# A change to a kernel

A Trainium2 kernel in Tile for eight cores. Each change is traced through the code before it is run; then its result is given, and at the end why.

## The inputs

From the reference program:

~~~python
D_MODEL = 1024
BATCH = 1
SEQ = 2048
DEPTH = 1
CHUNK = 64
Q_BLOCK = 128
DIFF_HEADS = 4
DIFF_HEAD_DIM = 64
DIFF_V_DIM = 2 * DIFF_HEAD_DIM
DIFF_WIDTH = DIFF_HEADS * DIFF_V_DIM
RET_HEADS = 4
RET_KEY_DIM = 64
RET_V_DIM = 128
RET_WIDTH = RET_HEADS * RET_V_DIM
MIX_WIDTH = DIFF_WIDTH + RET_WIDTH
D_FF = 2816
CONV_WIDTH = 3
EPS = 1e-6
IN_SPLIT = (DIFF_HEADS * 2 * DIFF_HEAD_DIM, DIFF_HEADS * 2 * DIFF_HEAD_DIM, DIFF_WIDTH,
            RET_HEADS * RET_KEY_DIM, RET_HEADS * RET_KEY_DIM, RET_WIDTH, RET_WIDTH)
IN_WIDTH = sum(IN_SPLIT)
kernel_name = "hymba_style_diffattn_retention_convffn"
_first_inputs = setup_float32
_narrow_inputs = setup_float32
~~~

The reference program's inputs, by name, type and shape, before any split over the cores:

~~~text
x: bfloat16 [1, 2048, 1024]
norm_mix_g: bfloat16 [1, 1024]
w_in: bfloat16 [1, 1024, 3072]
lambda_q1: bfloat16 [1, 64]
lambda_k1: bfloat16 [1, 64]
lambda_q2: bfloat16 [1, 64]
lambda_k2: bfloat16 [1, 64]
diff_subln_g: bfloat16 [1, 128]
ret_gn_g: bfloat16 [1, 512]
w_out: bfloat16 [1, 1024, 1024]
norm_ffn_g: bfloat16 [1, 1024]
w_up: bfloat16 [1, 1024, 5632]
conv_w: bfloat16 [1, 3, 2816]
conv_b: bfloat16 [1, 2816]
w_down: bfloat16 [1, 2816, 1024]
final_norm_g: bfloat16 [1024]
~~~

## The kernel

This version passes the check below. Parts that the changes do not touch are left out, as marked.

~~~python
import numpy as np
import concourse.bass as bass
import concourse.tile as tile
from concourse import mybir
from concourse.libnrt import PhysicalAddress, get_dma_mask_from_physical, logical_to_physical_core_id
from concourse.masks import make_identity
BF = mybir.dt.bfloat16
F32 = mybir.dt.float32
F16 = mybir.dt.float16
ACT = mybir.ActivationFunctionType
ALU = mybir.AluOpType
AX = mybir.AxisListType
GROUPS = [list(range(8))]
EPS = 1e-6
D = 1024
NF = 22
def input_shard_spec():
    return {}
def _tables():
    lg = np.log1p(-np.exp2(-5.0 - np.arange(4)))
    n = np.arange(128)
    same = (n[:, None] // 64) <= (n[None, :] // 64)
    intra = np.stack([np.exp(lg[h] * np.abs(n[:, None] - n[None, :])) * same for h in range(4)], 1)
    head = lambda hp: 2 * hp + (n // 64)
    rqdec = np.stack([np.exp(lg[head(hp)][:, None] * (n[None, :] + 1.0)) for hp in range(2)], 1)
    rkdec = np.exp(lg[None, :] * (127.0 - n[:, None]))
    g128 = np.stack([np.exp(lg[head(hp)] * 128.0) for hp in range(2)], 1)
    ret = np.concatenate([intra.reshape(128, -1), rqdec.reshape(128, -1), rkdec, g128], 1)
    dist = np.zeros((8, 128, 2, 8, 128), np.float64)
    i = n[:, None]
    j = n[None, :]
    for c in range(8):
        for tab, qb in enumerate((c, 8 + c)):
            for r in range(8):
                qp = 128 * qb + i
                kp = 128 * r + j
                ok = (kp // 64) <= (qp // 64)
                dist[c, :, tab, r, :] = np.where(ok, -np.abs(qp - kp), -1.0e30)
    lin = dist[:, :, 1].reshape(1024, 1024).astype(np.float16)
    msk = dist[:, :, 0].reshape(1024, 1024).astype(np.float32)
    return ret.astype(np.float32), lin, msk
def kernel(tc, ins, outs):
    nc = tc.nc
    out = outs[0]
    ret_np, lin_np, msk_np = _tables()
    ret_d = nc.inline_tensor(ret_np, name="ret_tab")
    lin_d = nc.inline_tensor(lin_np, name="lin_tab")
    msk_d = nc.inline_tensor(msk_np, name="msk_tab")
    x_d = ins["x"][0]
    win_d = ins["w_in"][0].rearrange("(k p) n -> p k n", p=128)
    wout_d = ins["w_out"][0].rearrange("(k p) n -> p k n", p=128)
    wup_d = ins["w_up"][0].rearrange("(k p) n -> p k n", p=128)
    wdn_d = ins["w_down"][0].rearrange("(k p) n -> p k n", p=128)
    from contextlib import ExitStack
    with ExitStack() as es:
        cp = es.enter_context(tc.tile_pool(name="const", bufs=1))
        sp = es.enter_context(tc.tile_pool(name="small", bufs=3))
        ar = es.enter_context(tc.tile_pool(name="arena", bufs=1))
        pa = es.enter_context(tc.tile_pool(name="psum", bufs=1, space=bass.MemoryType.PSUM))
        KB = 1024
        SLOT = [32 * KB + 8 * KB * i for i in range(10)]
        R1 = 112 * KB
        AT = R1 + 35 * KB
        G_OFF = [0, 16 * KB]
        def at_(shape, dt, name, off):
            return ar.tile(shape, dt, name=name, tag=name, offset=off)
        def bank(name, b, shape, dt=F32):
            return pa.tile(shape, dt, name=f"{name}{b}", tag=f"{name}{b}", offset=b * 2048)
        ops = []
        class Op:
            pass
        def op(eng, dur, prio, deps, fn, acq=(), rel=(), lat=0.1):
            x = Op()
            x.eng = (eng,) if isinstance(eng, str) else eng
            x.dur = dur if isinstance(dur, dict) else {e: dur for e in x.eng}
            x.prio, x.deps, x.fn, x.acq, x.rel, x.lat = prio, [d for d in deps if d is not None], fn, acq, rel, lat
            x.n = len(ops)
            x.done = None
            ops.append(x)
            return x
        xr = [cp.tile([128, D], BF, name=f"xr{t}") for t in range(2)]
        for arm in tc.SwitchCoreId([mybir.EngineType.SP], n=128):
            me = arm.logical % 8
            for t in range(2):
                nc.sync.dma_start(out=xr[t][:], in_=x_d[1024 * t + 128 * me:1024 * t + 128 * me + 128, :])
        spid = nc.sync.partition_id()
        vpid = nc.vector.partition_id()
        def dep(a, b, cls):
            tc.add_manual_dep(a.ins, b.ins.name, mybir.DependencyInfo(cls, mybir.DependencyReason.DATA), reason="issue order")
        def after(a, b):
            dep(a, b, mybir.DependencyClass.Sync)
        hist = []
        trig = [None]
        def big(dst, src):
            d = nc.sync.dma_start(out=dst, in_=src)
            if len(hist) >= 2:
                after(d, hist[-2])
            hist.append(d)
            if trig[0] is not None:
                after(d, trig[0])
                trig[0] = None
            return d
        W = {}
        def wload(nm, src, off):
            W[nm] = at_(list(src.shape), BF, "w_" + nm, off)
            return big(W[nm][:], src)
        vg = cp.tile([16, 128], BF, name="vg")
        nc.scalar.dma_start(out=vg[0:8, :], in_=ins["norm_mix_g"][0].rearrange("(k p) -> k p", p=128))
        nc.scalar.dma_start(out=vg[8:16, :], in_=ins["norm_ffn_g"][0].rearrange("(k p) -> k p", p=128))
        mhalf = cp.tile([128, 8], F32, name="mhalf")
        nc.gpsimd.memset(mhalf[:], -0.5)
        warm = cp.tile([128, 8], F32, name="warm")
        nc.scalar.activation(warm[:], mhalf[:], ACT.Exp)
        ident = cp.tile([128, 128], BF, name="ident")
        make_identity(nc, ident[:])
        vec = cp.tile([128, 128], BF, name="vec")
        OFF = {"dq": 0, "dk": 512, "dv": 1024, "rqk": 1536, "rv": 2048, "rg": 2560}
        wsrc = lambda nm: win_d[:, :, OFF[nm]:OFF[nm] + 512]
        for i, nm in enumerate(("dk", "dv", "dq")):
            wload(nm, wsrc(nm), SLOT[i])
        msk = cp.tile([128, 1024], F32, name="msk")
        lin = cp.tile([128, 1024], F16, name="lin")
        big(msk[:], msk_d[bass.ds(spid * 128, 128), :])
        dist = {(0, 0): msk[:], (1, 0): lin[:], (1, 1): msk[:]}
        rett = at_([128, 774], F32, "rett", R1)
        rgn = at_([128, 512], BF, "rgn", R1 + 3104)
        lamt = cp.tile([128, 4, 64], BF, name="lamt")
        gN = cp.tile([128, 16], F32, name="gN")
        pt = bank("tr", 6, [128, 1024], BF)
        nc.tensor.transpose(pt[:, 0:16], vg[:], ident[0:16, 0:16])
        nc.vector.tensor_copy(gN[:], pt[:, 0:16])
        lastpe = []
        def inorder(i):
            if lastpe is not None:
                if lastpe:
                    dep(i, lastpe[-1], mybir.DependencyClass.NoSync)
                lastpe.append(i)
        def busy_pe(n):
            z = bank("z", 4, [128, 512])
            for i in range(n):
                inorder(nc.tensor.matmul(z[:, 0:128], lhsT=ident[:], rhs=ident[:], start=True, stop=True))
        busy_pe(21)
        prev = []
        def rsqrt(src, n, eps, tag):
            v = sp.tile([128, 8], F32, name="v", tag="rv" + tag)
            first = nc.gpsimd.tensor_scalar(v[:, 0:n], src, eps, None, ALU.add)
            if prev and tag == "a":
                dep(first, prev[-1], mybir.DependencyClass.NoSync)
            r = sp.tile([128, 8], F32, name="r", tag="rr" + tag)
            prev.append(nc.gpsimd.tensor_tensor(r[:, 0:n], v[:, 0:n], mhalf[:, 0:n], ALU.pow))
            return r
        def transpose8(src, n=8, b=6):
            tr = bank("tr", b, [128, 1024], BF)
            for k in range(n):
                inorder(nc.tensor.transpose(tr[:, k * 128:(k + 1) * 128], src(k), ident[:]))
            return tr
        def gained(dst, tr, g_cols):
            nc.vector.tensor_tensor(dst, tr[:].rearrange("p (k q) -> p k q", k=8),
                                    g_cols.unsqueeze(2).broadcast_to([128, 8, 128]), ALU.mult)
        qT = cp.tile([128, 4, 256], BF, name="qT")
        gate = cp.tile([128, 2, 512], BF, name="gate")
        oT = [cp.tile([128, 8, 128], BF, name=f"oT{t}") for t in range(2)]
        G = [at_([128, 8, 1024], BF, f"G{t}", G_OFF[t]) for t in range(2)]
        o = R1 + 3104 + 1024
        def r1(shape, dt, name, nbytes, off=None):
            nonlocal o
            if off is None:
                off = o
                o += nbytes
            return at_(shape, dt, name, off)
        intra = rett[:, 0:512]
        rqdec = rett[:, 512:768].rearrange("p (h q) -> p h q", h=2)
        rkdec = rett[:, 768:772]
        g128 = rett[:, 772:774]
        hT = r1([128, 8, 256], BF, "hT", 4096)
        hoff = o
        hrow = [r1([128, D], BF, f"hrow{t}", 2048) for t in range(2)]
        koff = o
        kvm = [r1([128, 1024], BF, f"kvm{t}", 2048) for t in range(2)]
        rk = r1([128, 2, 256], BF, "rk", 1024)
        rks = r1([128, 2, 256], BF, "rks", 1024)
        rkT = r1([128, 2, 256], BF, "rkT", 1024)
        rv = r1([128, 2, 512], BF, "rv", 2048)
        stm = r1([128, 8, 64], BF, "stm", 1024)
        rcv = r1([128, 8, 64], BF, "rcv", 1024)
        cin = r1([128, 512], F32, "cin", 2048)
        dtab = r1([128, 512], F32, "dtab", 2048)
        sc = r1([128, 512], F32, "sc", 2048)
        sd = r1([128, 8, 64], BF, "sd", 1024)
        ssel = r1([128, 8, 64], BF, "ssel", 1024)
        th = r1([128, 512], BF, "th", 1024)
        hg = r1([128, 512], BF, "hg", 1024)
        assert o <= AT, o - R1
        for t in range(2):
            ss = sp.tile([128, 1], F32, name="ss", tag="ssa")
            if t == 0:
                nc.scalar.activation(hrow[t][:], xr[t][:], ACT.Square, scale=1.0 / 32, accum_out=ss[:])
            else:
                nc.vector.tensor_tensor_reduce(hrow[t][:], xr[t][:], xr[t][:], 1.0 / D, 0.0, ALU.mult, ALU.add, accum_out=ss[:])
            r = rsqrt(ss[:], 1, EPS, "a")
            sm = nc.vector.tensor_scalar_mul(hrow[t][:], xr[t][:], r[:, 0:1])
            tr2 = transpose8(lambda k: hrow[t][:, (k + 5) * 128:(k + 6) * 128], 3, b=2 + t)
            tr = transpose8(lambda k: hrow[t][:, k * 128:(k + 1) * 128], 5, b=6 + t)
            for k in range(5, 8):
                nc.scalar.mul(hT[:, k, t * 128:(t + 1) * 128], tr2[:, (k - 5) * 128:(k - 4) * 128], gN[:, k:k + 1])
            nc.vector.tensor_tensor(hT[:, 0:5, t * 128:(t + 1) * 128], tr[:, 0:640].rearrange("p (k q) -> p k q", k=5),
                                    gN[:, 0:5].unsqueeze(2).broadcast_to([128, 5, 128]), ALU.mult)
        busy_pe(3)
        lastpe = None
        def late(d):
            after(d, sm)
        rqp = r1([128, 4, 256], BF, "rqp", 0, hoff)
        rqd = r1([128, 4, 256], BF, "rqd", 0, hoff + 2048)
        late(nc.gpsimd.memset(vec[:], 0.0))
        for i, k in enumerate(("lambda_q1", "lambda_k1", "lambda_q2", "lambda_k2")):
            late(nc.gpsimd.dma_start(out=lamt[:, i, :], in_=ins[k][0].partition_broadcast(128)))
        late(nc.gpsimd.dma_start(out=hg[:], in_=ins["ret_gn_g"][0].partition_broadcast(128)))
        nc.gpsimd.tensor_scalar_mul(rgn[:], hg[:], 0.5)
        late(nc.sync.dma_start(out=vec[16:82, :], in_=ins["conv_w"][0].rearrange("w (k p) -> (w k) p", p=128)))
        late(nc.sync.dma_start(out=vec[82:104, :], in_=ins["conv_b"][0].rearrange("(k p) -> k p", p=128)))
        late(nc.sync.dma_start(out=vec[104:105, :], in_=ins["diff_subln_g"][:, :]))
        for z in (cin, dtab, rqp):
            late(nc.gpsimd.memset(z[:], 0.0))
        cin3 = cin[:].rearrange("p (h e b) -> p h e b", h=2, e=16)
        sc3 = sc[:].rearrange("p (h e b) -> p h e b", h=2, e=16)
        PEu = 0.24
        T0 = 14.0
        have = {nm: op("DMA", 0.0, -1, [], lambda: None) for nm in ("hT0", "hT1", "dk", "dv", "dq", "msk")}
        for nm, tm in (("hT0", 14.5), ("hT1", 15.5), ("dk", 15.0), ("dv", 18.2), ("dq", 21.5), ("msk", 23.5)):
            have[nm].done = tm
        V = {}
        def loader(nm, src, off, dur, prio, deps):
            have[nm] = op("DMA", dur, prio, deps, lambda: wload(nm, src, off), lat=2.0)
        def mmt(b):
            return bank("mm", b, [128, 512])
        def rows_mm(p, w, t, c0=0, n=512):
            for k in range(8):
                nc.tensor.matmul(p[:, 0:n], lhsT=hT[:, k, t * 128:(t + 1) * 128], rhs=w[:, k, c0:c0 + n],
                                 start=(k == 0), stop=(k == 7))
        def proj(key, nm, prio, t, deps=(), c0=0, n=512):
            def fn(b):
                V[key] = mmt(b["mm"])
                rows_mm(V[key], W[nm], t, c0, n)
            return op("PE", 8 * PEu * n / 512, prio, [have[nm], have[f"hT{t}"], *deps], fn, acq=("mm",))
        kvop = [None, None]
        kvpe = [None, None]
        kvc_ = [None, None]
        for t in range(2):
            def fdk(b, t=t):
                V["dk", t] = p = mmt(b["mm"])
                for h in range(4):
                    for k in range(8):
                        nc.tensor.matmul(p[:, h * 128:(h + 1) * 128], lhsT=W["dk"][:, k, h * 128:(h + 1) * 128],
                                         rhs=hT[:, k, t * 128:(t + 1) * 128], start=(k == 0), stop=(k == 7))
            e1 = op("PE", 2.0, t, [have["dk"], have[f"hT{t}"]], fdk, acq=("mm",))
            c1 = op("ACT", 0.5, t, [e1], lambda t=t: nc.scalar.copy(kvm[t][:, 0:512], V["dk", t][:]), rel=((e1, "mm"),))
            e2 = proj(("dv", t), "dv", t, t)
            kvpe[t] = e2
            def fdv(t=t):
                V["kvc", t] = nc.vector.tensor_copy(kvm[t][:, 512:1024], V["dv", t][:])
            c2 = op("DVE", 0.6, t, [e2], fdv, rel=((e2, "mm"),))
            def fkv(t=t):
                with tc.collective(replica_groups=GROUPS, shared_outs=[G[t][:]], sems=1, stream=f"kv{t}") as cc:
                    cc.remote_dma_broadcast_einops(G[t][:], kvm[t][:], remote_sem=cc.sems[0], repeat="R p f -> S p R f")
                    cc.wait_inc(cc.sems[0], 16, acquire=[G[t][:]], expected_ns=7000)
            kvc_[t] = [c1, c2]
            kvop[t] = op("DMA", 5.9, t + 2, [c1, c2], fkv, lat=1.5)
        loader("rqk", wsrc("rqk"), SLOT[3], 3.2, 2.1, kvc_[0])
        def frett():
            after(nc.sync.dma_start(out=rett[:], in_=ret_d[:, :]), V["kvc", 0])
            for hp in range(2):
                nc.gpsimd.tensor_scalar(dtab[:].rearrange("p (h e b) -> p h e b", h=2, e=16)[:, hp, :, 1:16],
                                        cin3[:, hp, :, 1:16], g128[:, hp:hp + 1], None, ALU.add)
        have["rett"] = op("DMA", 1.2, 2.0, kvc_[0], frett, lat=2.0)
        loader("rv", wsrc("rv"), SLOT[4], 3.2, 2.2, kvc_[0])
        loader("rg", wsrc("rg"), SLOT[5], 3.2, 3.1, kvc_[1])
        have["lin"] = op("DMA", 0.8, 3.05, kvc_[1], lambda: big(lin[:], lin_d[bass.ds(spid * 128, 128), :]), lat=2.0)
        rkop, rqop = [], []
        for t in range(2):
            e = proj(("rk", t), "rqk", 4, t, c0=256, n=256)
            c = op("ACT", 0.26, 4, [e], lambda t=t: nc.scalar.copy(rk[:, t, :], V["rk", t][:, 0:256]))
            def frks(t=t):
                p = V["rk", t]
                nc.vector.tensor_tensor(
                    rks[:, t, :].rearrange("p (h d) -> p h d", h=4), p[:, 0:256].rearrange("p (h d) -> p h d", h=4),
                    rkdec.unsqueeze(2).broadcast_to([128, 4, 64]), ALU.mult)
            c2 = op("DVE", 0.34, 4, [e, c, have["rett"]], frks, rel=((e, "mm"),))
            rkop.append((c, c2))
        def frq(b):
            V["rq"] = p = mmt(b["mm"])
            for hp in range(2):
                for k in range(8):
                    nc.tensor.matmul(p[:, hp * 256:(hp + 1) * 256], lhsT=W["rqk"][:, k, hp * 128:(hp + 1) * 128],
                                     rhs=hT[:, k, :], start=(k == 0), stop=(k == 7))
        rqe = op("PE", 2.0, 6, [have["rqk"], have["hT1"]], frq, acq=("mm",))
        def frqp():
            for hp in range(2):
                for a in range(2):
                    sl = slice(64 * a, 64 * a + 64)
                    nc.scalar.mul(rqp[sl, 2 * hp + a, :], V["rq"][sl, hp * 256:(hp + 1) * 256], 0.125)
        def frqd():
            nc.gpsimd.tensor_tensor(
                rqd[:].rearrange("p (h a) (t q) -> p h (a t) q", a=2, t=2), rqp[:].rearrange("p (h a) (t q) -> p h (a t) q", a=2, t=2),
                rqdec.unsqueeze(2).broadcast_to([128, 2, 4, 128]), ALU.mult)
        rq1 = op("ACT", 1.04, 5, [rqe], frqp, rel=((rqe, "mm"),))
        rq2 = op("POOL", 2.2, 5, [rq1, have["rett"]], frqd)
        dqop = []
        for hh in range(2):
            def fdq(b, hh=hh):
                V["dq", hh] = p = mmt(b["mm"])
                for h in (2 * hh, 2 * hh + 1):
                    for k in range(8):
                        nc.tensor.matmul(p[:, (h % 2) * 256:(h % 2 + 1) * 256], lhsT=W["dq"][:, k, h * 128:(h + 1) * 128],
                                         rhs=hT[:, k, :], start=(k == 0), stop=(k == 7))
            def fdqc(hh=hh):
                for h in (2 * hh, 2 * hh + 1):
                    nc.scalar.mul(qT[:, h, :], V["dq", hh][:, (h % 2) * 256:(h % 2 + 1) * 256], 0.125 * 2.0 ** (2 * (h + 1)))
            e = op("PE", 2.0, 3 + 3 * hh, [have["dq"], have["hT1"]], fdq, acq=("mm",))
            dqop.append(op("ACT", 0.6, 3 + 3 * hh, [e], fdqc, rel=((e, "mm"),)))
        def frkT(b):
            V["rkT"] = tr = bank("tr", 6, [128, 1024], BF)
            for t in range(2):
                for hp in range(2):
                    nc.tensor.transpose(tr[:, (hp * 2 + t) * 128:(hp * 2 + t + 1) * 128],
                                        rk[:, t, hp * 128:(hp + 1) * 128], ident[:])
# ... lines 326 to 336 left out
            def fst(b, t=t):
                V["st", t] = p = mmt(b["mm"])
                for hp in range(2):
                    nc.tensor.matmul(p[:, hp * 256:(hp + 1) * 256], lhsT=rks[:, t, hp * 128:(hp + 1) * 128],
                                     rhs=rv[:, t, hp * 256:(hp + 1) * 256], start=True, stop=True)
# ... lines 342 to 344 left out
            c2 = op("DVE", 0.35, 6, [e, c], lambda t=t: nc.vector.tensor_copy(stm5[64:128, :, t, :, :], p5(t)[64:128, :, :, 1, :]),
                    rel=((e, "mm"),))
            stop_ += [c, c2]
        def exch(dst, src):
            with tc.collective(replica_groups=GROUPS, shared_outs=[dst[:]], sems=1, stream="st") as cc:
                inc = cc.remote_dma_broadcast_einops(dst[:], src[:], remote_sem=cc.sems[0], rearrange="R p S f -> S p R f")
                trig[0] = cc.last_trigger
                cc.wait_inc(cc.sems[0], inc, acquire=[dst[:]], expected_ns=2000)
        x1 = op("DMA", 0.4, 0, stop_, lambda: exch(rcv, stm), lat=2.0)
        rcv5 = rcv[:].rearrange("p r (t h e) -> p r t h e", t=2, h=2)
        def fcin():
            nc.scalar.copy(cin3[:, :, :, 1:9], rcv5[:, :, 0, :, :].rearrange("p r h e -> p h e r"))
            nc.scalar.copy(cin3[:, :, :, 9:16], rcv5[:, 0:7, 1, :, :].rearrange("p r h e -> p h e r"))
        x2 = op("ACT", 0.7, 0, [x1], fcin)
        x3_ = op("DVE", 1.12, 0, [x2], lambda: nc.vector.tensor_tensor_scan(sc[:], dtab[:], cin[:], 0.0, ALU.mult, ALU.add))
        sd5 = sd[:].rearrange("p s (t h e) -> p s t h e", t=2, h=2)
        def fsd():
            for t in range(2):
                nc.scalar.copy(sd5[:, :, t, :, :].rearrange("p s h e -> p h e s"), sc3[:, :, :, 8 * t:8 * t + 8])
        x4 = op("ACT", 0.7, 0, [x3_], fsd)
        x5 = op("DMA", 0.4, 0, [x4], lambda: exch(ssel, sd), lat=2.0)
        ssel5 = ssel[:].rearrange("p r (t h e) -> p r t h e", t=2, h=2)
        vT = cp.tile([128, 128], F32, name="vT")
        gsub = cp.tile([128, 1], F32, name="gsub")
        lprod = cp.tile([128, 2, 64], F32, name="lprod")
        lsum = cp.tile([128, 2], F32, name="lsum")
        lexp = cp.tile([128, 2], F32, name="lexp")
        neglam = cp.tile([128, 1], F32, name="neglam")
        def fvT(b):
            V["vT"] = bank("tr", 6, [128, 1024], BF)
            nc.tensor.transpose(V["vT"][:, 0:128], vec[:], ident[:])
        def fvT2():
            nc.vector.tensor_copy(vT[:], V["vT"][:, 0:128])
            nc.vector.tensor_scalar_mul(gsub[:], vT[:, 104:105], 0.8)
            nc.vector.tensor_tensor(lprod[:], lamt[:, 0::2, :], lamt[:, 1::2, :], ALU.mult)
            nc.vector.reduce_sum(lsum[:], lprod[:], AX.X)
        have["vec"] = op("DMA", 0, -1, [], lambda: None)
        have["vec"].done = 25.0
        e = op("PE", 0.1, 5, [have["vec"]], fvT, acq=("tr",))
        e = op("DVE", 0.7, 5, [e], fvT2, rel=((e, "tr"),))
        e = op("ACT", 0.1, 5, [e], lambda: nc.scalar.activation(lexp[:], lsum[:], ACT.Exp))
        lamop = op("DVE", 0.1, 5, [e], lambda: nc.vector.tensor_scalar(
            neglam[:], lexp[:, 1:2], lexp[:, 0:1], -0.2, ALU.subtract, ALU.add))
        FT = [(0, 4), (4, 8), (8, 12), (12, 16), (16, 20), (20, 22)]
        HB = 2816
        bsrc = lambda i: wup_d[:, :, HB + FT[i][0] * 128:HB + FT[i][1] * 128]
        asrc = lambda i: wup_d[:, :, FT[i][0] * 128:FT[i][1] * 128]
        aob = cp.tile([128, 4, 128], BF, name="aob")
        expop = []
        def attention(t, P0):
            osb = {}
            ss = sp.tile([128, 4], F32, name="ass", tag="ass")
            l0s = sp.tile([128, 4], F32, name="l0s", tag="l0s")
            nch = t + 1
            last = []
            for h in range(4):
# ... lines 401 to 403 left out
                def alloc(h=h, st=st):
                    st["L"] = sp.tile([128, 2, 2], F32, name="L", tag="L")
                    st["Mx"] = sp.tile([128, 2, 2], F32, name="Mx", tag="Mx")
                    st["negm"] = sp.tile([128, 2], F32, name="negm", tag="negm")
                    st["Lt"] = sp.tile([128, 2], F32, name="Lt", tag="Lt")
                    st["cf"] = sp.tile([128, 2], F32, name="cf", tag="cf")
                ttr = {}
                for ch in range(nch):
                    def fqk(b, ch=ch, h=h, st=st):
                        if ch == 0:
                            alloc(h, st)
                        for comp in range(2):
                            st["s", comp, ch] = bank("s", 2 + 2 * b["s%d" % comp], [128, 1024])
                        for n in range(2):
                            for comp in range(2):
                                sl = slice(64 * comp, 64 * comp + 64)
                                nc.tensor.matmul(st["s", comp, ch][:, n * 512:(n + 1) * 512],
                                                 lhsT=qT[sl, h, t * 128:(t + 1) * 128],
                                                 rhs=G[ch][sl, 4 * n:4 * n + 4, h * 128:(h + 1) * 128],
                                                 start=True, stop=True)
                    e = op("PE", 0.7, pr - 0.5, [kvop[ch], dqop[h // 2]], fqk, acq=("s0", "s1"))
                    for comp in range(2):
                        def fttr(b, comp=comp, ch=ch, st=st, slope=slope):
                            st["S", comp, ch] = at_([128, 1024], F32, f"S{b['S']}", AT + 4 * KB * b["S"])
                            nc.vector.tensor_tensor_reduce(
                                st["S", comp, ch][:], st["s", comp, ch][:], dist[t, ch], slope, -3.0e38, ALU.add, ALU.max,
                                accum_out=st["Mx"][:, comp, ch:ch + 1])
                            if ch == nch - 1:
                                if nch == 2:
                                    nc.vector.tensor_reduce(st["negm"][:, comp:comp + 1], st["Mx"][:, comp, :], AX.X, ALU.max, negate=True)
                                else:
                                    nc.vector.tensor_scalar_mul(st["negm"][:, comp:comp + 1], st["Mx"][:, comp, 0:1], -1.0)
                        ttr[comp, ch] = op("DVE", 1.16, pr, [e, have["msk"] if t == 0 or ch == 1 else have["lin"]], fttr, acq=("S",),
                                           rel=((e, "s%d" % comp),))
                ex = {}
                for comp in range(2):
                    for ch in range(nch):
                        def fex(b, comp=comp, ch=ch, st=st):
                            st["P", comp, ch] = at_([128, 1024], BF, f"P{b['P']}", AT + 16 * KB + 2 * KB * b["P"])
                            nc.scalar.activation(st["P", comp, ch][:], st["S", comp, ch][:], ACT.Exp,
                                                 bias=st["negm"][:, comp:comp + 1], accum_out=st["L"][:, comp, ch:ch + 1])
# ... lines 445 to 447 left out
                def fcf(h=h, st=st):
                    if nch == 2:
                        nc.vector.tensor_tensor(st["Lt"][:], st["L"][:, :, 0], st["L"][:, :, 1], ALU.add)
                        l0, l1 = st["Lt"][:, 0:1], st["Lt"][:, 1:2]
                    else:
                        l0, l1 = st["L"][:, 0, 0:1], st["L"][:, 1, 0:1]
                    nc.vector.reciprocal(st["cf"][:, 0:1], l1)
                    nc.vector.scalar_tensor_tensor(st["cf"][:, 1:2], l0, st["cf"][:, 0:1], neglam[:], ALU.mult, ALU.mult)
                    nc.vector.scalar_tensor_tensor(l0s[:, h:h + 1], l0, EPS, l0, ALU.mult, ALU.mult)
                cfo = op("DVE", 0.4, pr - 0.2, list(ex.values()) + [lamop], fcf)
                av = None
                for ch in range(nch):
                    pool = t == 1 and ch == 0
                    def fcs(ch=ch, st=st):
                        nc.vector.tensor_scalar_mul(st["P", 1, ch][:], st["P", 1, ch][:], st["cf"][:, 1:2])
                    def fcomb(ch=ch, st=st, eng=nc.gpsimd if pool else nc.vector):
                        eng.tensor_tensor(st["P", 0, ch][:], st["P", 0, ch][:], st["P", 1, ch][:], ALU.add)
                    cb = op("DVE", 0.4, pr - 0.2, [cfo], fcs)
                    cb = op("POOL" if pool else "DVE", 2.15 if pool else 0.62, pr - 0.2, [cb], fcomb, rel=((ex[1, ch], "P"),))
                    def ftr(b, ch=ch, st=st):
                        st["tr", ch] = transpose8(lambda j: st["P", 0, ch][:, j * 128:(j + 1) * 128])
                    te = op("PE", 0.7, pr - 0.4, [cb], ftr, acq=("tr",), rel=((ex[0, ch], "P"),))
                    def fev(b, eng, ch=ch, st=st):
                        st["at", ch] = at_([128, 1024], BF, f"at{b['at']}", AT + 30 * KB + 2 * KB * b["at"])
                        (nc.scalar.copy if eng == "ACT" else nc.vector.tensor_copy)(st["at", ch][:], st["tr", ch][:])
                    ev = op(("ACT", "DVE"), {"ACT": 0.9, "DVE": 0.6}, pr - 0.3, [te], fev, acq=("at",), rel=((te, "tr"),))
                    def fav(b, ch=ch, h=h, st=st):
                        if ch == 0:
                            st["o"] = bank("o", 7, [128, 512])
                        for j in range(8):
                            nc.tensor.matmul(st["o"][:, 0:128], lhsT=st["at", ch][:, j * 128:(j + 1) * 128],
                                             rhs=G[ch][:, j, 512 + h * 128:512 + (h + 1) * 128],
                                             start=(ch == 0 and j == 0), stop=(ch == nch - 1 and j == 7))
# ... lines 481 to 483 left out
                def fos(h=h, st=st):
                    if "t" not in osb:
                        osb["t"] = at_([128, 4, 128], F32, "osb", AT + 34 * KB)
                    nc.scalar.copy(osb["t"][:, h, :], st["o"][:, 0:128])
                    junk = sp.tile([128, 128], BF, name="jk", tag="jk", bufs=1)
                    nc.scalar.activation(junk[:], osb["t"][:, h, :], ACT.Square, scale=128.0 ** -0.5, accum_out=ss[:, h:h + 1])
                hd = op("ACT", 0.45, pr - 0.3, [av], fos, rel=((av0, "o"),))
                def f1p(h=h, st=st):
                    st["r"] = sp.tile([128, 1], F32, name="ar", tag="ar")
                    nc.gpsimd.tensor_tensor(st["r"][:], ss[:, h:h + 1], l0s[:, h:h + 1], ALU.add)
                    nc.gpsimd.tensor_tensor(st["r"][:], st["r"][:], mhalf[:, 0:1], ALU.pow)
                e = op("POOL", 0.7, pr, [hd], f1p, lat=0.2)
                last.append(op("DVE", 0.2, pr - 0.4, [e], lambda h=h, st=st: nc.vector.tensor_scalar_mul(
                    aob[:, h, :], osb["t"][:, h, :], st["r"][:, 0:1])))
# ... lines 498 to 500 left out
                def f2(b, q=q):
                    V["ao", t, q] = transpose8(lambda h: aob[:, 2 * q + h, :], 2)
# ... lines 503 to 506 left out
            endop = op("ACT", 0.0, pr, outs_, lambda: None)
            return endop
        def retention_out(t, P0, tail):
            rge = proj(("rg", t), "rg", P0, t)
            c = op("ACT", 0.48, P0, [rge] + tail, lambda: nc.scalar.activation(th[:], V["rg", t][:], ACT.Tanh, scale=0.5))
            def fg():
                nc.vector.scalar_tensor_tensor(gate[:, t, :], th[:], 1.0, V["rg", t][:], ALU.add, ALU.mult)
            go = op("DVE", 0.6, P0, [c], fg, rel=((rge, "mm"),))
            go = op("POOL", 1.2, P0, [go], lambda: nc.gpsimd.tensor_tensor(gate[:, t, :], gate[:, t, :], rgn[:], ALU.mult))
            def fs(b):
                V["rs", t] = p = mmt(b["mm"])
                for h in range(4):
                    nc.tensor.matmul(p[:, h * 128:(h + 1) * 128], lhsT=rkT[:, h // 2, t * 128:(t + 1) * 128],
                                     rhs=rqp[:, h, t * 128:(t + 1) * 128], start=True, stop=True)
            e = op("PE", 0.4, P0, [rkTop, rq1], fs, acq=("mm",))
            pc = op("DVE", 0.6, P0, [e, have["rett"]], lambda: nc.vector.tensor_tensor(prt[:, t, :], V["rs", t][:], intra, ALU.mult),
                    rel=((e, "mm"),))
            def fpv(b):
                V["ro", t] = p = mmt(b["mm"])
                for h in range(4):
                    nc.tensor.matmul(p[:, h * 128:(h + 1) * 128], lhsT=prt[:, t, h * 128:(h + 1) * 128],
                                     rhs=rv[:, t, h * 128:(h + 1) * 128], start=True, stop=False)
                    nc.tensor.matmul(p[:, h * 128:(h + 1) * 128], lhsT=rqd[:, h, t * 128:(t + 1) * 128],
                                     rhs=ssel5[:, :, t, h // 2, :], start=False, stop=True)
            e = op("PE", 0.9, P0, [pc, x5, rq2], fpv, acq=("mm",))
            mv = sp.tile([128, 4, 2], F32, name="mv", tag="mv")
            def fbn():
                for h in range(4):
                    st = sp.tile([128, 6], F32, name="st", tag="st")
                    nc.vector.bn_stats(st[:], V["ro", t][:, h * 128:(h + 1) * 128])
                    nc.vector.bn_aggr(mv[:, h, :], st[:])
            c = op("DVE", 1.1, P0, [e], fbn)
            def fr():
                V["rr", t] = rsqrt(mv[:, :, 1], 4, EPS, "g")
                V["rm", t] = sp.tile([128, 4], F32, name="rm", tag="rm")
            pw = op("POOL", 1.3, P0, [c], fr)
            pw = op("DVE", 0.1, P0, [pw], lambda: nc.vector.scalar_tensor_tensor(
                V["rm", t][:], mv[:, :, 0], -1.0, V["rr", t][:, 0:4], ALU.mult, ALU.mult))
            def fo():
                for h in range(4):
                    nc.scalar.activation(rob[:, h, :], V["ro", t][:, h * 128:(h + 1) * 128], ACT.Identity,
                                         bias=V["rm", t][:, h:h + 1], scale=V["rr", t][:, h:h + 1])
            c = op("ACT", 1.16, P0, [pw, lz] + tail, fo, rel=((e, "mm"),))
            c = op("DVE", 0.36, P0, [c, go], lambda: nc.vector.tensor_tensor(
                rob[:].rearrange("p h e -> p (h e)"), rob[:].rearrange("p h e -> p (h e)"), gate[:, t, :], ALU.mult))
            def ft(b):
                V["rt", t] = transpose8(lambda h: rob[:, h, :], 4)
            e = op("PE", 0.45, P0, [c], ft, acq=("tr",))
            return op(("ACT", "DVE"), {"ACT": 0.5, "DVE": 0.4}, P0, [e],
                      lambda eng: (nc.scalar.copy if eng == "ACT" else nc.vector.tensor_copy)(
                          oT[t][:, 4:8, :].rearrange("p a b -> p (a b)"), V["rt", t][:, 0:512]), rel=((e, "tr"),))
        attA = attention(0, 10)
        rob = None
        prt = at_([128, 2, 512], BF, "prt", AT + 28 * KB)
        lazy = {}
        def fl():
            nonlocal rob
            rob = r1([128, 4, 128], BF, "rob", 0, koff)
# ... lines 565 to 567 left out
        for i in range(2):
            loader(f"wo{i}", wout_d[:, 4 * i:4 * i + 4, :], SLOT[6 + i], 3.2, 4 + i * 0.1, kvc_[1])
        bslot = [SLOT[8], SLOT[9], SLOT[0], SLOT[1], SLOT[2], SLOT[3]]
        freed = {2: kvpe[1], 3: kvpe[1], 4: dqop[1], 5: rqe}
        for i in range(6):
            loader(f"b{i}", bsrc(i), bslot[i], 3.2 if i < 5 else 1.6, 5 + i * 0.1, [freed.get(i)] + kvc_[1])
        loader("a0", asrc(0), SLOT[4], 3.2, 6.0, [rvop[1]])
        loader("a5", asrc(5), SLOT[3] + 4096, 1.6, 6.1, [rqe])
        loader("a1", asrc(1), SLOT[5], 3.2, 6.2, [retB])
        loader("a2", asrc(2), R1, 3.2, 6.3, [retB])
        loader("a3", asrc(3), R1 + 8 * KB, 3.2, 6.4, [retB])
        F = {}
        FW = NF * 128
        def falloc():
            nonlocal o
            o = R1 + 16 * KB
            F["h2T"] = [r1([128, 8, 130], BF, f"h2T{t}", 2080) for t in range(2)]
            F["foff"] = o
            F["hrow2"] = r1([128, D], BF, "hrow2", 2048)
            F["halo"] = [r1([128, 9, 16], BF, f"halo{t}", 288) for t in range(2)]
            F["halm"] = [r1([128, 16], BF, f"halm{t}", 32) for t in range(2)]
            F["bt"] = [r1([128, FW], BF, "bt0", 5632), None]
            F["ct"] = [r1([128, FW], BF, "ct0", 5632), None]
            assert o <= AT, o - R1
            nc.gpsimd.memset(F["halo"][0][:, 0, :], 0.0)
        fal = op("POOL", 0.05, 13, [retB], falloc)
        def out_proj(t, P0, deps):
            xs = []
            for n in range(2):
                def fm(b, n=n):
                    V["op", t, n] = p = mmt(b["mm"])
                    for k in range(8):
                        kk = (k + 4) % 8
                        nc.tensor.matmul(p[:], lhsT=oT[t][:, kk, :], rhs=W[f"wo{kk // 4}"][:, kk % 4, n * 512:(n + 1) * 512],
                                         start=(k == 0), stop=(k == 7))
                e = op("PE", 2.0, P0, deps + [have["wo0"], have["wo1"]], fm, acq=("mm",))
                xs.append(op("DVE", 0.6, P0, [e], lambda n=n: nc.vector.tensor_tensor(
                    xr[t][:, n * 512:(n + 1) * 512], V["op", t, n][:], xr[t][:, n * 512:(n + 1) * 512], ALU.add), rel=((e, "mm"),)))
            ss = sp.tile([128, 1], F32, name="ss", tag="ssb")
            e = op("ACT", 1.04, P0, xs + [fal], lambda: nc.scalar.activation(F["hrow2"][:], xr[t][:], ACT.Square, scale=1.0 / 32, accum_out=ss[:]))
            def fr():
                V["nr", t] = rsqrt(ss[:], 1, EPS, "b")
            e = op("POOL", 0.8, P0, [e], fr)
            e = op("DVE", 0.4, P0, [e], lambda: nc.vector.tensor_scalar_mul(F["hrow2"][:], xr[t][:], V["nr", t][:, 0:1]))
            def ft(b):
                V["nt", t] = transpose8(lambda k: F["hrow2"][:, k * 128:(k + 1) * 128])
            e = op("PE", 0.7, P0, [e], ft, acq=("tr",))
            def fg():
                gained(F["h2T"][t][:, :, 2:130], V["nt", t], gN[:, 8:16])
                nc.vector.tensor_copy(F["halm"][t][:].rearrange("p (k q) -> p k q", k=8), F["h2T"][t][:, :, 128:130])
            hb = op("DVE", 1.25, P0, [e], fg, rel=((e, "tr"),))
            def fx():
                dst = F["halo"][t][:, 1:9, :]
                with tc.collective(replica_groups=GROUPS, shared_outs=[dst], sems=1, stream=f"halo{t}") as cc:
                    cc.remote_dma_broadcast_einops(dst, F["halm"][t][:], remote_sem=cc.sems[0], repeat="R p f -> S p R f")
                    trig[0] = cc.last_trigger
                    cc.wait_inc(cc.sems[0], 16, acquire=[dst], expected_ns=2000)
            e = op("DMA", 0.1, 0, [hb], fx, lat=2.2)
            def fh():
                if t == 1:
                    nc.vector.tensor_copy(F["halo"][1][:, 0, :], F["halo"][0][:, 8, :])
                nc.vector.tensor_copy(F["h2T"][t][:, :, 0:2],
                                      F["halo"][t][:, bass.ds(vpid, 1), :].rearrange("p o (k q) -> p (o k) q", k=8))
            return hb, op("DVE", 0.15, P0, [e], fh)
        def ffn(t, P0, hb, ha, extra):
            bops, aops = [], []
            for i in range(6):
                f0, f1 = FT[i]
                def fb(b, i=i, f0=f0, f1=f1):
                    V["fb", t, i] = p = mmt(b["mm"])
                    for f in range(f0, f1):
                        for k in range(8):
                            nc.tensor.matmul(p[:, (f - f0) * 128:(f - f0 + 1) * 128],
                                             lhsT=W[f"b{i}"][:, k, (f - f0) * 128:(f - f0 + 1) * 128],
                                             rhs=F["h2T"][t][:, k, 2:130], start=(k == 0), stop=(k == 7))
                e = op("PE", 0.53 * (f1 - f0), P0 + 0.1 * i, [hb, have[f"b{i}"]] + extra, fb, acq=("mm",))
                n = (f1 - f0) * 128
                bops.append(op(("ACT", "DVE"), {"ACT": n / 512 * 0.4 + 0.15, "DVE": n / 512 * 0.53 + 0.07}, P0, [e],
# ... lines 646 to 648 left out
            for j, i in enumerate((0, 5, 1, 2, 3, 4)):
                f0, f1 = FT[i]
                for g0, g1 in ((f0, f0 + 2), (f0 + 2, f1)):
                    if g0 >= g1:
                        continue
                    def fa(b, i=i, g0=g0, g1=g1, f0=f0):
                        V["fa", t, g0] = p = mmt(b["mm"])
                        for f in range(g0, g1):
                            c0 = (f - g0) * 130
                            for k in range(8):
                                nc.tensor.matmul(p[:, c0:c0 + 130], lhsT=W[f"a{i}"][:, k, (f - f0) * 128:(f - f0 + 1) * 128],
                                                 rhs=F["h2T"][t][:, k, :], start=(k == 0), stop=(k == 7))
                    e = op("PE", 0.54 * (g1 - g0), P0 + 1 + 0.1 * j, [ha, have[f"a{i}"]] + extra, fa, acq=("mm",))
                    def fci(g0=g0, g1=g1):
                        for f in range(g0, g1):
                            c0 = (f - g0) * 130
                            nc.scalar.activation(F["ct"][t][:, f * 128:(f + 1) * 128], V["fa", t, g0][:, c0 + 2:c0 + 130],
                                                 ACT.Identity, bias=vT[:, 82 + f:83 + f],
                                                 scale=vT[:, 16 + 44 + f:16 + 44 + f + 1])
                    c = op("ACT", 0.3 * (g1 - g0), P0 + 1, [e], fci)
                    def fcv(g0=g0, g1=g1):
                        for f in range(g0, g1):
                            c0 = (f - g0) * 130
                            p = V["fa", t, g0]
                            cs = F["ct"][t][:, f * 128:(f + 1) * 128]
                            nc.vector.scalar_tensor_tensor(cs, p[:, c0 + 1:c0 + 129], vT[:, 16 + 22 + f:16 + 22 + f + 1], cs, ALU.mult, ALU.add)
                            nc.vector.scalar_tensor_tensor(cs, p[:, c0:c0 + 128], vT[:, 16 + f:16 + f + 1], cs, ALU.mult, ALU.add)
                    aops.append(op("DVE", 0.53 * (g1 - g0), P0 + 1, [c], fcv, rel=((e, "mm"),)))
                    pend.setdefault(i, []).append(aops[-1])
            gl = []
            for i in (0, 5, 1, 2, 3, 4):
                f0, f1 = FT[i]
                def fge(f0=f0, f1=f1):
                    sl = F["ct"][t][:, f0 * 128:f1 * 128]
                    nc.scalar.activation(sl, sl, ACT.Gelu_apprx_tanh)
                def fgm(f0=f0, f1=f1):
                    sl = F["ct"][t][:, f0 * 128:f1 * 128]
                    nc.vector.tensor_tensor(sl, sl, F["bt"][t][:, f0 * 128:f1 * 128], ALU.mult)
                g = op("ACT", 0.2 + 0.42 * (f1 - f0) / 4, P0 + 2, pend[i] + expop, fge)
                gl.append(op("DVE", 0.35, P0 + 2, [g, bops[i]], fgm))
            return gl
        hbA, haA = out_proj(0, 14, [attA, retA])
        attB = attention(1, 20)
        hbB, haB = out_proj(1, 19, [attB, retB])
        loader("a4", asrc(4), AT, 3.2, 6.5, [attB])
        glA = ffn(0, 30, hbA, haA, [])
        def balloc():
            F["ct"][1] = at_([128, FW], BF, "ct1", AT + 8 * KB)
            F["bt"][1] = at_([128, FW], BF, "bt1", AT + 8 * KB + 5632)
        bal = op("POOL", 0.0, 1, [attB], balloc, acq=("s1", "o"))
        moreb = bal
        def ffng():
            F["fng"] = at_([128, D], BF, "fng", F["foff"])
            nc.gpsimd.dma_start(out=F["fng"][:], in_=ins["final_norm_g"][:].partition_broadcast(128))
        fgo = op("POOL", 0.5, 60, [hbB], ffng)
        glB = ffn(1, 40, hbB, haB, [bal])
        wdo = [0, 8 * KB, 16 * KB, 24 * KB, SLOT[6], AT + 8 * KB + 2 * 5632]
        for i, ((a, b), off) in enumerate(zip(FT, wdo)):
            loader(f"d{i}", wdn_d[:, a:b, :], off, 3.2 if i < 5 else 1.6, 7 + 0.1 * i, [attB] if i != 4 else [hbB])
        def down(t, P0, gl, prev):
            x3 = {}
# ... lines 710 to 714 left out
            for n in range(2):
                e = e00
                for gi, i in enumerate(order):
                    f0, f1 = FT[i]
                    def fd(b, n=n, gi=gi, f0=f0, f1=f1, i=i):
                        if n == 0 and gi == 0:
                            V["dn", t] = bank("s", 2 + 2 * b["s0"], [128, 1024])
                        for f in range(f0, f1):
                            nc.tensor.matmul(V["dn", t][:, n * 512:(n + 1) * 512], lhsT=F["ct"][t][:, f * 128:(f + 1) * 128],
                                             rhs=W[f"d{i}"][:, f - f0, n * 512:(n + 1) * 512],
                                             start=(gi == 0 and f == f0), stop=(gi == 5 and f == f1 - 1))
                    e0 = e
                    e = op("PE", 0.26 * (f1 - f0), P0 + n, [ready[i], have[f"d{i}"], e], fd,
                           acq=("s0",) if n == 0 and gi == 0 else ())
                    if n == 0 and gi == 0:
                        e00 = e
                es_.append(e)
            ss = sp.tile([128, 2], F32, name="ss2", tag="ssf")
            def fadd(n):
                if n == 0:
                    V["x3", t] = at_([128, D], F32, "x3", SLOT[7])
                    V["x3g", t] = at_([128, D], F32, "x3g", SLOT[3])
                    V["obf", t] = at_([128, D], BF, f"obf{t}", SLOT[7] + 4096 + 2048 * t)
                sl = slice(n * 512, n * 512 + 512)
                nc.vector.tensor_tensor(V["x3", t][:, sl], V["dn", t][:, sl], xr[t][:, sl], ALU.add)
            def fsq(n):
                sl = slice(n * 512, n * 512 + 512)
                nc.scalar.activation(V["obf", t][:, sl], V["x3", t][:, sl], ACT.Square, scale=1.0 / 32, accum_out=ss[:, n:n + 1])
            def fgn(n):
                sl = slice(n * 512, n * 512 + 512)
                nc.vector.tensor_tensor(V["x3g", t][:, sl], V["x3", t][:, sl], F["fng"][:, sl], ALU.mult)
            def fv0():
                V["v0", t] = sp.tile([128, 1], F32, name="fv", tag="fv")
                nc.gpsimd.tensor_scalar(V["v0", t][:], ss[:, 0:1], EPS, None, ALU.add)
# ... lines 749 to 756 left out
            def fr():
                V["fr", t] = sp.tile([128, 1], F32, name="fr", tag="fr")
                nc.gpsimd.tensor_tensor(V["v0", t][:], ss[:, 1:2], V["v0", t][:], ALU.add)
                nc.gpsimd.tensor_tensor(V["fr", t][:], V["v0", t][:], mhalf[:, 0:1], ALU.pow)
            e = op("POOL", 0.7, P0, sq, fr)
            c1 = op("DVE", 0.4, P0, [e] + sg, lambda: nc.vector.tensor_scalar_mul(
                V["obf", t][:, 0:640], V["x3g", t][:, 0:640], V["fr", t][:]))
            c = op("ACT", 0.45, P0, [e] + sg, lambda: nc.scalar.mul(
                V["obf", t][:, 640:1024], V["x3g", t][:, 640:1024], V["fr", t][:]))
            def fout():
                if t == 1:
                    return gather0()
                GO = at_([128, 8, D], BF, "GO0", SLOT[8])
                with tc.collective(replica_groups=GROUPS, shared_outs=[GO[:]], sems=1, stream=f"out{t}") as cc:
                    cc.remote_dma_broadcast_einops(GO[:], V["obf", t][:], remote_sem=cc.sems[0], repeat="R p f -> S p R f")
                    cc.wait_inc(cc.sems[0], 16, acquire=[GO[:]], expected_ns=7000)
                for q in range(4):
                    eng = nc.sync
                    eng.dma_start(out=out[0, t * 1024 + 256 * q:t * 1024 + 256 * q + 256, :].rearrange("(r p) f -> p r f", p=128),
                                  in_=GO[:, 2 * q:2 * q + 2, :])
            op("DMA", 8.0, 80 + t, [c, c1, gz] + upl, fout)
            return c
        upl = glB
        GB = {}
        def gzero():
            GB["a"] = at_([128, 4, D], BF, "GOa", SLOT[0])
            GB["b"] = [at_([128, 4, 512], BF, f"GOb{i}", SLOT[1] + 4096 * i) for i in range(2)]
            nc.gpsimd.memset(GB["a"][:], 0.0)
            for z in GB["b"]:
                nc.gpsimd.memset(z[:], 0.0)
        gz = op("POOL", 9.0, 45, glB, gzero)
        def gather0():
            obf, ga, gb = V["obf", 1], GB["a"], GB["b"]
            nbits = lambda ms: sum(bin(m).count("1") for m in ms)
            with tc.collective(replica_groups=GROUPS, shared_outs=[ga[:], gb[0][:], gb[1][:]], sems=3, stream="out1") as cc:
                for arm in tc.SwitchCoreId([mybir.EngineType.Pool], n=128):
# ... lines 793 to 796 left out
                    def send(dst, src, sem):
                        cc.remote_dma(dst, src, remote_sem=cc.sems[sem], pid=to.pnc, routing_id=to.rid, dma_engine_mask=masks[me])
# ... lines 799 to 803 left out
                    else:
                        cc.wait_entry_barrier(synchronizes=[ga[:]])
                        cc.wait_inc(cc.sems[0], nbits(masks[1:4]), acquire=[ga[:]], expected_ns=1500)
                        for i in range(2):
                            cc.wait_inc(cc.sems[1 + i], nbits(masks[4:]), acquire=[gb[i][:]], expected_ns=2500)
            nc.sync.dma_start(out=out[0, 1024:1152, :], in_=obf[:])
            nc.sync.dma_start(out=out[0, 1152:1536, :].rearrange("(r p) f -> p r f", p=128), in_=ga[:, 1:4, :])
            for i in range(2):
                nc.sync.dma_start(out=out[0, 1536:2048, 512 * i:512 * i + 512].rearrange("(r p) f -> p r f", p=128), in_=gb[i][:])
        dA = down(0, 50, glA, [])
        down(1, 60, glB, [dA])
        import heapq
        HOLD = 0.5
        free = {"mm": [0, 1], "s0": [0], "s1": [1], "tr": [0], "o": [0], "S": [0, 1, 2, 3], "P": list(range(6)), "at": [0, 1]}
        held = {}
        busy = {e: 0.0 for e in ("PE", "ACT", "DVE", "POOL", "DMA")}
        rel_at = []
        todo = [x for x in ops if x.done is None]
        order = []
        now = T0
        while todo:
# ... lines 825 to 827 left out
            for eng in busy:
# ... lines 829 to 855 left out
                busy[eng] = end
                x.done = end + x.lat
                for src, r_ in x.rel:
                    rel_at.append((end + 0.05, r_, held.pop((src.n, r_))))
# ... lines 860 to 867 left out
        ET = mybir.EngineType
# ... lines 869 to 879 left out
~~~

## The check

Each version is built for the chip and then run in the instruction-level simulator with its race detector on. The run must end, and the outputs must be finite and agree with the reference within bounds. A version can fail by a data race, a semaphore race, a deadlock, NaN or inf, wrong values, a read of memory that it has not written, or a refusal by the build. The simulator fills memory that was never written with NaN and refuses most reads of bytes that still belong to an earlier tile. Tile gives a tile its slot at its first write; tiles of one tag take their slots in the order in which the code first writes them, while other ready work may be reordered; a deadlock over slots is found when the kernel is built. The race detector takes semaphore waits and drains, with what follows from them, as order. Queue order serves between TensorE's matmuls and transposes, except in the row-tile case below; on another engine it does not order a compute instruction's write after an earlier compute instruction's read, whatever the distance. It also counts as data races, when nothing orders them, two engines on one PSUM bank and 32-partition quadrant, reads included; two matmuls from different row tiles of one tiling mode into one bank and quadrant; and two Pool instructions in which different Q7 cores both read or both write the same 16 partitions, the cores being counted from each operand's start partition. A wait on an engine's compute instruction covers its earlier compute instructions. Most reads of SBUF or PSUM bytes last written under another tensor's name are refused, padding included.

## Change 1, to the kernel above

~~~diff
--- before.py
+++ after.py
@@ -25,7 +25,8 @@
     rqdec = np.stack([np.exp(lg[head(hp)][:, None] * (n[None, :] + 1.0)) for hp in range(2)], 1)
     rkdec = np.exp(lg[None, :] * (127.0 - n[:, None]))
     g128 = np.stack([np.exp(lg[head(hp)] * 128.0) for hp in range(2)], 1)
-    ret = np.concatenate([intra.reshape(128, -1), rqdec.reshape(128, -1), rkdec, g128], 1)
+    ret = np.concatenate([intra.reshape(128, -1), rqdec.reshape(128, -1)], 1).astype(np.float16)
+    retf = np.concatenate([rkdec, g128], 1).astype(np.float32)
     dist = np.zeros((8, 128, 2, 8, 128), np.float64)
     i = n[:, None]
     j = n[None, :]
@@ -35,15 +36,16 @@
                 qp = 128 * qb + i
                 kp = 128 * r + j
                 ok = (kp // 64) <= (qp // 64)
-                dist[c, :, tab, r, :] = np.where(ok, -np.abs(qp - kp), -1.0e30)
+                dist[c, :, tab, r, :] = np.where(ok, 2048 - np.abs(qp - kp), -60000.0)
     lin = dist[:, :, 1].reshape(1024, 1024).astype(np.float16)
-    msk = dist[:, :, 0].reshape(1024, 1024).astype(np.float32)
-    return ret.astype(np.float32), lin, msk
+    msk = dist[:, :, 0].reshape(1024, 1024).astype(np.float16)
+    return ret, retf, lin, msk
 def kernel(tc, ins, outs):
     nc = tc.nc
     out = outs[0]
-    ret_np, lin_np, msk_np = _tables()
+    ret_np, retf_np, lin_np, msk_np = _tables()
     ret_d = nc.inline_tensor(ret_np, name="ret_tab")
+    retf_d = nc.inline_tensor(retf_np, name="retf_tab")
     lin_d = nc.inline_tensor(lin_np, name="lin_tab")
     msk_d = nc.inline_tensor(msk_np, name="msk_tab")
     x_d = ins["x"][0]
@@ -118,11 +120,13 @@
         wsrc = lambda nm: win_d[:, :, OFF[nm]:OFF[nm] + 512]
         for i, nm in enumerate(("dk", "dv", "dq")):
             wload(nm, wsrc(nm), SLOT[i])
+        wload("rqk", wsrc("rqk"), SLOT[3])
         msk = cp.tile([128, 1024], F32, name="msk")
+        mskh = at_([128, 1024], F16, "mskh", AT + 30 * KB)
         lin = cp.tile([128, 1024], F16, name="lin")
-        big(msk[:], msk_d[bass.ds(spid * 128, 128), :])
         dist = {(0, 0): msk[:], (1, 0): lin[:], (1, 1): msk[:]}
-        rett = at_([128, 774], F32, "rett", R1)
+        rett = at_([128, 768], F16, "rett", R1)
+        retf = at_([128, 6], F32, "retf", R1 + 1536)
         rgn = at_([128, 512], BF, "rgn", R1 + 3104)
         lamt = cp.tile([128, 4, 64], BF, name="lamt")
         gN = cp.tile([128, 16], F32, name="gN")
@@ -170,8 +174,8 @@
             return at_(shape, dt, name, off)
         intra = rett[:, 0:512]
         rqdec = rett[:, 512:768].rearrange("p (h q) -> p h q", h=2)
-        rkdec = rett[:, 768:772]
-        g128 = rett[:, 772:774]
+        rkdec = retf[:, 0:4]
+        g128 = retf[:, 4:6]
         hT = r1([128, 8, 256], BF, "hT", 4096)
         hoff = o
         hrow = [r1([128, D], BF, f"hrow{t}", 2048) for t in range(2)]
@@ -225,8 +229,8 @@
         sc3 = sc[:].rearrange("p (h e b) -> p h e b", h=2, e=16)
         PEu = 0.24
         T0 = 14.0
-        have = {nm: op("DMA", 0.0, -1, [], lambda: None) for nm in ("hT0", "hT1", "dk", "dv", "dq", "msk")}
-        for nm, tm in (("hT0", 14.5), ("hT1", 15.5), ("dk", 15.0), ("dv", 18.2), ("dq", 21.5), ("msk", 23.5)):
+        have = {nm: op("DMA", 0.0, -1, [], lambda: None) for nm in ("hT0", "hT1", "dk", "dv", "dq", "rqk")}
+        for nm, tm in (("hT0", 14.5), ("hT1", 15.5), ("dk", 15.0), ("dv", 18.2), ("dq", 21.5), ("rqk", 26.0)):
             have[nm].done = tm
         V = {}
         def loader(nm, src, off, dur, prio, deps):
@@ -265,13 +269,18 @@
                     cc.wait_inc(cc.sems[0], 16, acquire=[G[t][:]], expected_ns=7000)
             kvc_[t] = [c1, c2]
             kvop[t] = op("DMA", 5.9, t + 2, [c1, c2], fkv, lat=1.5)
-        loader("rqk", wsrc("rqk"), SLOT[3], 3.2, 2.1, kvc_[0])
+        def fmsk():
+            after(nc.sync.dma_start(out=mskh[:], in_=msk_d[bass.ds(spid * 128, 128), :]), V["kvc", 0])
+        e = op("DMA", 0.8, 2.0, kvc_[0], fmsk, lat=2.0)
+        have["msk"] = op("DVE", 1.2, 0, [e], lambda: nc.vector.scalar_tensor_tensor(
+            msk[:], mskh[:], 1.0e26, mskh[:], ALU.mult, ALU.min))
         def frett():
-            after(nc.sync.dma_start(out=rett[:], in_=ret_d[:, :]), V["kvc", 0])
+            nc.sync.dma_start(out=rett[:], in_=ret_d[:, :])
+            nc.sync.dma_start(out=retf[:], in_=retf_d[:, :])
             for hp in range(2):
                 nc.gpsimd.tensor_scalar(dtab[:].rearrange("p (h e b) -> p h e b", h=2, e=16)[:, hp, :, 1:16],
                                         cin3[:, hp, :, 1:16], g128[:, hp:hp + 1], None, ALU.add)
-        have["rett"] = op("DMA", 1.2, 2.0, kvc_[0], frett, lat=2.0)
+        have["rett"] = op("DMA", 0.6, 2.0, kvc_[0], frett, lat=2.0)
         loader("rv", wsrc("rv"), SLOT[4], 3.2, 2.2, kvc_[0])
         loader("rg", wsrc("rg"), SLOT[5], 3.2, 3.1, kvc_[1])
         have["lin"] = op("DMA", 0.8, 3.05, kvc_[1], lambda: big(lin[:], lin_d[bass.ds(spid * 128, 128), :]), lat=2.0)
~~~

### Trace

1. The diff, hunk by hunk.
- `_tables`: `ret` becomes fp16 [128, 768] (`intra`, `rqdec`); new fp32 `retf` [128, 6] (`rkdec`, `g128`).
- `dist`: allowed entries become `2048 - |qp - kp|`, masked entries -60000; `msk` table becomes fp16.
- New inline tensor `retf_tab`.
- `wload("rqk", ...)` into `SLOT[3]` moves to the prologue; new tile `mskh` fp16 [128, 1024] at `AT + 30 KB`; the prologue load of `msk` goes; `rett` is fp16 at `R1`; `retf` sits at `R1 + 1536`.
- `rkdec = retf[:, 0:4]`, `g128 = retf[:, 4:6]`.
- `have`: "msk" is replaced by "rqk", done at 26.0.
- The `rqk` loader goes; `fmsk` loads `mskh`; a DVE op writes `msk` from `mskh`; `frett` loses its `after(...)` and loads two tiles.

2. Do the new values fit fp16? The largest finite fp16 value is 65504, so -60000 is finite. Integers up to 2048 are exact in fp16. For `msk` (tab 0, qb = c, keys 0..1023): core 0, row 0, key 0 gives 2048; core 7, row 127 (qp = 1023), key 0 gives 1025. For `lin` (tab 1, qb = 8 + c): core 0, qp = 1024, kp = 1023 gives 2047; core 7, qp = 2047, kp = 0 gives 1. Every `lin` entry is allowed, since kp // 64 ≤ 15 and qp // 64 ≥ 16. All allowed values are positive and exact.

3. What does the conversion write? `scalar_tensor_tensor(msk, mskh, 1.0e26, mskh, mult, min)` computes min(x · 1e26, x). The Trainium skill, page "VectorE: DVE Perf Modes", states that the engine computes in fp32 internally. For x = 2048: 2.0e29 against 2048, result 2048. For x = 1025: result 1025. For x = -60000: -6e30 against -60000, result -6e30. Both products lie far below the fp32 limit of 3.4e38, and `msk` is F32, so it holds distances plus 2048 and a finite mask of -6e30.

4. Does the shift by 2048 cancel? `fttr` forms S = (s + dist) · slope with a running max from -3.0e38. `qT` carries the factor `2.0 ** (2 * (h + 1))`, which points to slope = 2^(-2(h+1)); the line that defines `slope` is left out. For t = 0 only `msk` is used; for t = 1, ch 0 uses `lin` and ch 1 uses `msk`. Both carry the same +2048, so each allowed score of a row rises by 2048 · slope, and `negm`, the negated max over the chunks, removes it in `Exp(S + negm)`. A masked entry gives about -6e30 · slope, above -3.0e38, and its exponential is 0. Each row has an allowed key (its own position), so the max is a real score. Precision: fp32 spacing near 2048 is 2^-12, times a slope of at most 1/4 about 6e-5 in the exponent, well below the bf16 rounding of `P`. `L`, `cf` and `l0s` are computed after the max is subtracted and do not change.

5. Are the operands legal? The conversion has two SBUF inputs, both `mskh[:]` from partition 0, so they start in one quadrant. An fp16 tensor input to DVE already occurs with `lin` in `fttr`; here the second input of `pc`, `intra`, is fp16 SBUF beside one PSUM input, and only one input comes from PSUM. `frqd` on GpSimd now multiplies bf16 `rqp` by fp16 `rqdec`, all in SBUF. The Trainium skill, page "GPSIMD Engine Reference", says the ordinary elementwise path computes in fp32; on a restriction for an fp16 input beside a bf16 one, the Trainium skill does not say. `g128[:, hp:hp+1]` stays an fp32 pointer scalar. The three new DMAs on `nc.sync` copy fp16 to fp16 and fp32 to fp32, so no cast is asked of HWDGE.

6. Is fp16 enough for the decay tables? The fastest head has lg = log1p(-1/32) ≈ -0.0317; at distance 128 the factor is exp(-4.06) ≈ 0.017, a normal fp16 number with relative error near 5e-4. The products land in bf16 `rqd` and in `prt` (bf16), whose rounding is coarser. `g128`, which the scan compounds, stays fp32.

7. Byte ranges at `R1`. `rett` takes 768 · 2 = 1536 bytes, [0, 1536). `retf` takes 24 bytes, [1536, 1560), or 1568 with padding; the offset is a multiple of 32. `rgn` starts at 3104. The old columns 768:772 and 772:774 map to `retf` 0:4 and 4:6, in the same concatenation order. `frks`, `frqd` and `pc` each list `have["rett"]`, so `frett` is emitted first, and the `dtab` instructions follow both DMAs inside `frett`. Each tile is written whole under its own name before a read. Later `a2` lands on [R1, R1 + 8 KB) after `retB`, an overlapping arena tile like the others.

8. Does `mskh` collide? It takes [AT + 30 KB, AT + 32 KB). `prt` is 2 · 512 · 2 = 2048 bytes at AT + 28 KB and ends at AT + 30 KB. `P5` ends at AT + 28 KB. `at0` is at `AT + 30 * KB + 2 * KB * 0`, the same bytes as `mskh`. The first `at0` write, `fev`, depends through `te`, `cb`, `cfo`, `ex` and `ttr` on `have["msk"]`: for t = 0 the `ttr` op lists it directly. So the conversion is emitted before `at0` is allocated. At run time the conversion writes `msk`, `fttr` reads it, and the chain S, P, transpose, `fev` is a chain of data dependencies with Tile's waits, so the last read of `mskh` is complete before `at0` is written. Nothing writes that range before `mskh`. No other reader of `mskh` exists.

9. Is `msk` written before its first read? All 1024 columns are written by the one DVE instruction; `fttr` for (0, 0) and (1, 1) depends on `have["msk"]`, which is now a scheduled op created before `attention(0, 10)` is called. The DVE op has no `acq` and one engine, so its lambda takes no argument, like `x3_`. The read-after-write on `msk` within DVE gets its wait from Tile. `spid` is a sync-engine value used on `nc.sync`.

10. The moved `rqk` load and the removed waits. `big` makes `rqk` wait on `hist[-2]`, the `dv` load. `SLOT[3]` = 56 KB, [56, 64 KB), has no earlier tenant; `b5` and `a5` still wait on `rqe`. Later loads chain on `dq` and `rqk`, earlier DMAs with no dependence on later work, so no cycle forms. The `after(..., V["kvc", 0])` removed from `frett` was pacing: `kvm` and `rett` share no bytes. It moves to `fmsk`, where `V["kvc", 0]` exists because the op depends on `kvc_[0]`. No collective or semaphore count changes. The scheduler loop is partly left out; the altered times shift emission order while keeping each declared dependency.

11. Weighing. No certain fault was found. The riskiest new access is `mskh` sharing bytes with `at0`; it is closed by `have["msk"] if t == 0 or ch == 1` in the `ttr` dependencies and the data chain from `msk` to `fev`. Smaller risks are the fp16 operand on GpSimd and the shifted emission order around slots reused by weight loads. The version is expected to pass.

Verdict before the run: it passes the check (chance of passing: 80 in 100).

### Result

The version passed the check.

## Why change 1 passed

A near version produced NaN or inf:

~~~text
concourse.bass_interp.WorkerFailure: Worker process crashed during simulation: 1 (exit code 1), 2 (exit code 1), 3 (exit code 1), 4 (exit code 1), 5 (exit code 1), 6 (exit code 1), 7 (exit code 1), 8 (exit code 1)
Worker 1 raised bass_rust.NonfiniteError: msk_tab has 118784 nonfinite elements, 90.625%
(The other workers' errors are in this exception's `raised`, and on stderr.)
~~~

From that version to this one:

~~~diff
--- before.py
+++ after.py
@@ -37,5 +37,5 @@
                 kp = 128 * r + j
                 ok = (kp // 64) <= (qp // 64)
-                dist[c, :, tab, r, :] = np.where(ok, -np.abs(qp - kp), -np.inf)
+                dist[c, :, tab, r, :] = np.where(ok, 2048 - np.abs(qp - kp), -60000.0)
     lin = dist[:, :, 1].reshape(1024, 1024).astype(np.float16)
     msk = dist[:, :, 0].reshape(1024, 1024).astype(np.float16)
@@ -122,5 +122,6 @@
             wload(nm, wsrc(nm), SLOT[i])
         wload("rqk", wsrc("rqk"), SLOT[3])
-        msk = cp.tile([128, 1024], F16, name="msk")
+        msk = cp.tile([128, 1024], F32, name="msk")
+        mskh = at_([128, 1024], F16, "mskh", AT + 30 * KB)
         lin = cp.tile([128, 1024], F16, name="lin")
         dist = {(0, 0): msk[:], (1, 0): lin[:], (1, 1): msk[:]}
@@ -270,6 +271,8 @@
             kvop[t] = op("DMA", 5.9, t + 2, [c1, c2], fkv, lat=1.5)
         def fmsk():
-            after(nc.sync.dma_start(out=msk[:], in_=msk_d[bass.ds(spid * 128, 128), :]), V["kvc", 0])
-        have["msk"] = op("DMA", 0.8, 2.0, kvc_[0], fmsk, lat=2.0)
+            after(nc.sync.dma_start(out=mskh[:], in_=msk_d[bass.ds(spid * 128, 128), :]), V["kvc", 0])
+        e = op("DMA", 0.8, 2.0, kvc_[0], fmsk, lat=2.0)
+        have["msk"] = op("DVE", 1.2, 0, [e], lambda: nc.vector.scalar_tensor_tensor(
+            msk[:], mskh[:], 1.0e26, mskh[:], ALU.mult, ALU.min))
         def frett():
             nc.sync.dma_start(out=rett[:], in_=ret_d[:, :])
~~~

The delicate place is the fp16 mask table. The near version kept `-np.inf` in `np.where(ok, -np.abs(qp - kp), -np.inf)` and loaded it straight into an F16 `msk`. The message names that tensor: "msk_tab has 118784 nonfinite elements, 90.625%". The count matches core 0's [128, 1024] slice: rows 0 to 63 allow 64 keys, rows 64 to 127 allow 128, so 64 · 64 + 64 · 128 = 12288 are allowed and 131072 − 12288 = 118784 are masked. The deciding rule comes from the message: a non-finite value in the table stops the run, before any softmax arithmetic matters.

This version stores a finite `-60000.0`, below the fp16 limit of 65504, and makes every allowed entry positive with `2048 - np.abs(qp - kp)`. The line `scalar_tensor_tensor(msk[:], mskh[:], 1.0e26, mskh[:], ALU.mult, ALU.min)` then leaves positive entries unchanged and turns -60000 into -6e30, finite in the F32 `msk`. The +2048 also stands in `lin`, so `negm` removes it from both chunks.

`mskh` shares `AT + 30 * KB` with `at0`; `ttr` depends on `have["msk"]`, and the data chain from `msk` to `fev` puts the read first. Behaviour of -inf on a chip: not run.

The trace in hindsight. Steps 2 and 3 decided it: -60000 is finite in fp16 and the conversion gives a finite -6e30. Step 8 closed the overlap with `at0`.

Step 2's values 2048, 1025, 2047 and 1 recount correctly and bound the allowed entries: 1025 to 2048 in `msk`, 1 to 2047 in `lin`.

Step 4 inferred `slope` from the scale on `qT`; that line is left out. Step 10 rested on the partly left-out scheduler loop. The result settles, for the build and simulator only, the fp16 `rqdec` operand on GpSimd, the fp16 precision of step 6 and the shifted emission order.

To carry over. When a mask or bias table is narrowed to fp16, check that the masked value is finite in the stored table, and that any later widening step separates masked from allowed entries by a property the table guarantees, here the sign.
